# A change to a kernel

A Trainium2 kernel in raw Bass. Each change is traced through the code before it is run; then its result is given, and at the end why.

## The inputs

From the reference program:

~~~python
D_MODEL = 1024
BATCH = 1
SEQ = 512
DEPTH = 2
HEAD_DIM = 64
MIX_WIDTH = D_MODEL
HG_WIDTH = MIX_WIDTH // 4
S5_WIDTH = MIX_WIDTH // 4
ATTN_WIDTH = MIX_WIDTH - HG_WIDTH - S5_WIDTH
HG_HEADS = HG_WIDTH // HEAD_DIM
HG_CHUNK = 16
ATTN_HEADS = ATTN_WIDTH // HEAD_DIM
KV_HEADS = 2
KV_WIDTH = KV_HEADS * HEAD_DIM
Q_BLOCK = 128
ROPE_THETA = 10000.0
GRID_W = 64
S5_CH_PER_GROUP = 16
S5_GROUPS = S5_WIDTH // S5_CH_PER_GROUP
S5_STATE = 64
N_EXPERT_GROUPS = 4
EXPERTS_PER_GROUP = 8
N_EXPERTS = N_EXPERT_GROUPS * EXPERTS_PER_GROUP
TOP_K_IN_GROUP = 2
EXPERT_FF = D_MODEL // 2
MOE_BLOCK = 128
NORM_EPS = 1e-6
IN_SPLITS = (HG_WIDTH, HG_WIDTH, HG_WIDTH, HG_WIDTH, HG_WIDTH, ATTN_WIDTH, KV_WIDTH, KV_WIDTH, S5_WIDTH)
IN_WIDTH = sum(IN_SPLITS)
IN_OFFSETS = tuple(sum(IN_SPLITS[:i + 1]) for i in range(len(IN_SPLITS) - 1))
kernel_name = "hybrid_hgrn2_gqa_s5_hmoe_encoder"
~~~

The reference program's inputs, by name, type and shape:

~~~text
x: float32 [1, 512, 1024]
norm1_g: float32 [2, 1024]
w_in: float32 [2, 1024, 2304]
hgrn_lower_bounds: float32 [2, 2, 256]
hgrn_norm_g: float32 [2, 64]
attn_q_norm_g: float32 [2, 64]
attn_k_norm_g: float32 [2, 64]
s5_a_re: float32 [2, 2, 16, 64]
s5_a_im: float32 [2, 2, 16, 64]
s5_log_dt: float32 [2, 2, 16]
s5_b_re: float32 [2, 2, 16, 64, 16]
s5_b_im: float32 [2, 2, 16, 64, 16]
s5_c_re: float32 [2, 2, 16, 16, 64]
s5_c_im: float32 [2, 2, 16, 16, 64]
s5_d: float32 [2, 256]
s5_w_glu: float32 [2, 256, 256]
s5_b_glu: float32 [2, 256]
w_out: float32 [2, 1024, 1024]
norm2_g: float32 [2, 1024]
router_group_w: float32 [2, 1024, 4]
router_group_b: float32 [2, 4]
router_expert_w: float32 [2, 1024, 32]
router_expert_b: float32 [2, 32]
expert_w_gate: float32 [2, 32, 1024, 512]
expert_w_up: float32 [2, 32, 1024, 512]
expert_w_down: float32 [2, 32, 512, 1024]
final_norm_g: float32 [1024]
~~~

## The kernel

This version passes the check below. Parts that the changes do not touch are left out, as marked.

~~~python
from contextlib import ExitStack
import numpy as np
import concourse.bass as bass
from concourse import mybir
F32 = mybir.dt.float32
I32 = mybir.dt.int32
ALU = mybir.AluOpType
ACT = mybir.ActivationFunctionType
AX = mybir.AxisListType
P = 128
D = 1024
T = 512
L = 2
NB = T // P
KT = D // P
HD = 64
HG = 4
CH = 16
NCH = T // CH
CB = P // CH
QH = 8
# ... lines 22 to 24 left out
SC = 8
NK = T // SC
NPOW = SC + 1
# ... lines 28 to 32 left out
CAP = 64
NOVER = (2 * T) // CAP - 1
NROWS = (NE + NOVER) * CAP
RW = EG + NE
# ... lines 37 to 43 left out
    at, out = 0, {}
# ... lines 45 to 53 left out
PACK, PACK_W = _cols([
    ("lb", L * HG), ("lb_sum", L), ("hgrn_g", 1), ("q_g", 1), ("k_g", 1), ("s5_d", 2), ("b_glu", 2),
    ("router_b", RW), ("router_w", KT * RW), ("w_glu", 2 * 256), ("a_re", DG), ("a_im", DG), ("log_dt", DG)])
# ... lines 57 to 59 left out
def trunk(nc, x_in, w_in, w_out, pack, s5p, gains, wg, wu, wd, consts, out):
    ctx = ExitStack()
    with ctx:
# ... lines 63 to 69 left out
        ring = sb("ring", [P, 6, 4096])
        hbuf = sb("hbuf", [P, 8192])
        x = sb("x", [P, NB, D])
        raw = sb("raw", [P, 9216])
        qd = sb("qd", [P, 2048])
# ... lines 75 to 78 left out
        dec4 = sb("dec4", [P, HG * NCH])
# ... lines 80 to 83 left out
        def cst(name):
            a, n = CONST[name]
            return C[:, a:a + n]
# ... lines 87 to 89 left out
        ident = cst("ident")
        h = hbuf[:, 0:4096].rearrange("p (b d) -> p b d", b=NB)
        hT = hbuf[:, 4096:8192].rearrange("p (k t) -> p k t", k=KT)
        def tile(buf, at, n=T):
            return buf[:, at:at + n]
        Z = [tile(raw, 512 * i) for i in range(HG)]
        hq = [tile(raw, 2048 + 512 * i) for i in range(2)]
        ak = tile(raw, 3072)
        av = raw[:, 3584:4096].rearrange("p (b c) -> p b c", b=NB)
        aq = [tile(raw, 4096 + 512 * i) for i in range(4)]
        hg = [tile(raw, 6144 + 512 * i) for i in range(2)]
        hv = raw[:, 7168:8192].rearrange("p (b c) -> p b c", b=NB)
        uT = [tile(raw, 8192 + 512 * i) for i in range(2)]
        q_dec = [tile(qd, 512 * i) for i in range(HG)]
        k_dec = [ring[:, 4, 2048 + 512 * i:2560 + 512 * i] for i in range(HG)]
        k_end = Z
        ht_e, ht_s, ht_k, ht_f, ht_d0, ht_d1, ht_F, ht_R = (ring[:, 5, 512 * i:512 * i + 512] for i in range(8))
        dec_n = small[:, 0:NCH]
        dec_s = [dec4[:, NCH * i:NCH * i + NCH] for i in range(HG)]
# ... lines 109 to 116 stand in the diff
        o_sb = [ring[:, 2, 1536 + 512 * i:2048 + 512 * i] for i in range(2)]
# ... lines 118 to 124 stand in the diff
        s5 = hbuf[:, 4608:4608 + S5P_W]
        Bt = ring[:, 1, :].rearrange("p (d m) -> p d m", d=DG)
        cosT = ring[:, 0, 0:2048].rearrange("p (d k) -> p d k", d=DG)
        sinT = ring[:, 0, 2048:4096].rearrange("p (d k) -> p d k", d=DG)
        BtT = ring[:, 2, :].rearrange("p (d s c) -> p d s c", d=DG, s=SC)
        T1 = ring[:, 2, 0:2048].rearrange("p (d k) -> p d k", d=DG)
        T2 = ring[:, 2, 2048:4096].rearrange("p (d k) -> p d k", d=DG)
        rho = qd[:, 0:2048].rearrange("p (d k) -> p d k", d=DG)
# ... lines 133 to 135 left out
        Ct = hbuf[:, 0:4608].rearrange("p (d i c) -> p d i c", d=DG, i=NPOW)
        U5 = raw[:, 0:1024].rearrange("p (g k) -> p g k", g=G5)
        Y5 = raw[:, 1024:2048].rearrange("p (g k) -> p g k", g=G5)
        s_tmp = ring[:, 1, :]
        gt = [hbuf[:, 512 * i:512 * i + 512] for i in range(4)]
        yT = [tile(raw, 512 * i) for i in range(2)]
        pw = raw[:, 6144:6144 + 2048]
# ... lines 143 to 152 stand in the diff
        pick = [raw[:, 256 * i:256 * i + 256].rearrange("p (b s) -> p b s", b=NB) for i in range(2)]
        pick_t = raw[:, 512:768].rearrange("p (b s) -> p b s", b=NB)
        x_rows = [raw[:, 1024 + 512 * i:1536 + 512 * i] for i in range(2)]
        rel = [small[:, NB * i:NB * i + NB] for i in range(2)]
        xT = [raw[:, 2048 + 512 * i:2560 + 512 * i].rearrange("p (k c) -> p k c", k=KT) for i in range(2)]
# ... lines 158 to 162 left out
        pb = [ctx.enter_context(nc.psum_tensor(f"bank{i}", [P, 512], F32)) for i in range(8)]
# ... lines 164 to 178 left out
        with nc.Block() as block:
# ... lines 180 to 191 left out
            def _(act):
                act.wait_ge(s_x, 16)
                for b in range(NB):
                    nc.scalar.activation(hbuf[:, D * b:D * b + D], x[:, b, :], ACT.Square,
# ... lines 196 to 198 left out
                nc.scalar.activation(rms, sum_sq, ACT.Sqrt, bias=cst("eps"), scale=1.0 / D).then_inc(s_first, 1)
# ... lines 200 to 204 left out
        names = dict(
            pack="parameters loaded", gain2="norm 2 gain row loaded",
            s5p="S5 parameters loaded", h="DVE: h rows of a block",
            pe="PE: h^T and projection groups", ev_d="DVE: groups evacuated", ev_a="ACT: groups evacuated",
            dve="DVE: own chain", act="ACT: own chain", pool="Pool: own chain",
            lb_e="ACT: lower bound exp", lb="DVE: lower bounds ready",
            sig_e="ACT: exp(-z) or tanh(z/2) of a gate job", sig_r="DVE: that read", q_silu="DVE: silu(q) of a pair",
            q_copy="ACT: silu(q) copied to both halves", f_ready="DVE: forget gates of a head",
            f_split="Pool: scan operands of a head", head="DVE: decayed q, k of a head",
            r_sq="ACT: rope squares", r_y="DVE: rope gained tile", r_pe="PE: rope sums and swap",
            r_rs="ACT: rope rstd", r_done="DVE: rope tile done",
# ... lines 216 to 224 stand in the diff
            dt="ACT: S5 step sizes", ang="Pool: S5 angles", lam="ACT: S5 moduli, sines", den="Pool: S5 denominators",
            inv="DVE: S5 inverse denominators", bc="Pool: S5 Bt^T, then forward Ct", ct="DVE: S5 backward Ct", tab="Pool: S5 rotations",
            kp="PE: S5 kernels of a bank", ke="S5 kernels evacuated", kdiag="DVE: S5 kernel diagonal",
            m5="S5 chunk matrix loaded", rho="Pool: S5 decay rows", bt="PE: Bt of a bank", bt_e="ACT: odd banks of Bt evacuated",
            bt_v="DVE: even banks of Bt evacuated",
            xin="PE: S5 chunk inputs of a quarter", rot="DVE: S5 inputs rotated", z="DVE: S5 quarters scanned",
            zs="PE: S5 states swapped", xs="DVE: S5 states", y5="PE: S5 outputs", y5_e="S5 outputs evacuated",
            y_out="y stored", y_in="y loaded", ge="DVE: gelu argument", gx="ACT: gelu tanh", z5="DVE: gelu",
            glu="PE: GLU products", glx="ACT: GLU tanh", o_c="DVE: o_c of a tile",
            wo="PE: output projection groups", res="DVE: residual added", rms2="ACT: norm 2 root mean squares",
            h2="DVE: h rows", h2t="PE: h^T tiles", h2_d="DVE: h^T evacuated", h2_a="ACT: h^T evacuated",
            rl="PE: router logits", gs="DVE: group logits less maximum", gx2="ACT: group exp",
            sel="DVE: experts selected", sx="ACT: exp of the second's difference", cnt="PE: positions and counts",
            dest="DVE: destinations", oc="DVE: selection chain",
            oh="DVE: selection matrix of a block", over="DVE: weights, overflow blocks", xp="PE: token rows of a block selected",
            xp_e="ACT: token rows evacuated", xt="PE: token rows transposed", xt_e="ACT: transposed rows evacuated",
            gu="PE: gate and up", ee="ACT: tanh(gate/2)", er="DVE: tanh(gate/2) read",
            ec="DVE: expert chain", hid="DVE: hidden rows", ht="PE: hidden transposed", ht_e="DVE: hidden^T evacuated",
            dn="PE: down", ye="ACT: expert rows evacuated", stored="ACT: every expert row stored",
            moe="DVE: MoE residual", rms3="ACT: root mean squares of the next norm")
# ... lines 245 to 247 left out
        def flat(ap):
            return ap.rearrange("p a b -> p (a b)")
        def linker(engine, semaphore):
            at = [0]
            def link(ins):
                at[0] += 1
                ins.then_inc(semaphore, 1)
                engine.wait_ge(semaphore, at[0])
            return link
        NG = KT + 18
# ... lines 258 to 262 left out
        def weights(i):
            width = 512 if i < 4 else 256
            return ring[:, i, 0:8 * width].rearrange("p (k c) -> p k c", k=KT)
        w_o = [ring[:, 4 + i, :].rearrange("p (k c) -> p k c", k=KT) for i in range(2)]
        W_gate = [ring[:, 3 * i, :].rearrange("p (k c) -> p k c", k=KT) for i in range(2)]
        W_up = [ring[:, 3 * i + 1, :].rearrange("p (k c) -> p k c", k=KT) for i in range(2)]
        W_down = [ring[:, 3 * i + 2, :].rearrange("p (k c) -> p k c", k=FT) for i in range(2)]
        LOADS = [0, 0, 0, 0, 1, 1]
        NU = QH * NB
        RTI = [12, 13, 20, 21, 8, 9, 10, 11]
        target = {8: Z[0], 9: Z[1], 10: Z[2], 11: Z[3], 12: hq[0], 13: hq[1], 14: ak,
                  16: aq[0], 17: aq[1], 18: aq[2], 19: aq[3], 20: hg[0], 21: hg[1]}
        rope_x = [ak] + aq
        mixed = hq + aq + uT
# ... lines 277 to 279 left out
        def evac_views(n):
            bank = pb[n % 4 if n >= KT else n]
            if n < KT:
                return hT[:, n, :], bank[:, :]
            if n == 15:
                return flat(av), bank[:, :]
            if n in (22, 23):
                q = 2 * (n - 22)
                return flat(hv[:, q:q + 2, :]), bank[:, :]
            if n >= 24:
                return (uT[n - 24].rearrange("p (t k) -> p t k", t=SC),
# ... lines 291 to 296 stand in the diff
                for r in range(NE * CAP, NROWS, P):
                    n = min(P, NROWS - r)
                    sp.dma_start(ybuf[r:r + n], raw[0:n, 8192:9216]).then_inc(s_zeroed, 16)
            wait_evacuated(sp, 24)
# ... lines 301 to 304 left out
            sp.wait_ge(s["ke_t"], HG)
            for t in range(SC):
                sp.dma_start(U5[C5 * t:C5 * t + C5], u_dram[:, :, t, :].rearrange("g c k -> c g k")).then_inc(s["u_in"], 16)
            sp.wait_ge(s["hs_pe"], HG)
            sp.wait_ge(s["head"], HG)
            sp.wait_ge(s["q_silu"], 4)
            for i in range(2):
                sp.dma_start(ring[:, 4 + i, :], w_out[layer, i]).then_inc(slot[4 + i], 16)
            sp.wait_ge(s["ho"], HG)
            sp.dma_start(s5, s5p[layer]).then_inc(s["s5p"], 16)
            sp.wait_ge(s["kdiag"], 1)
            for t in range(SC):
                rows = slice(C5 * t, C5 * t + C5)
                sp.dma_start(M5[rows, :, C5 * t:P].rearrange("p g (i c) -> p g i c", c=C5),
                             Kf[:, :, 0:SC - t, :]).then_inc(s["m5"], 16)
                if t:
                    sp.dma_start(M5[rows, :, 0:C5 * t].rearrange("p g (i c) -> p g i c", c=C5),
# ... lines 322 to 385 left out
        def tensor_program(pe, layer):
            mm, tr = nc.tensor.matmul, nc.tensor.transpose
            def rope(j):
                pe.wait_ge(s["r_sq"], j + 1)
                if j:
                    pe.wait_ge(s["r_rs"], j)
                    pe.wait_ge(s["r_done"], j)
                mm(pb[6][:, :], cst("head_ones"), rope_sq[j], start=True, stop=True)
                pe.wait_ge(s["r_y"], j + 1)
                mm(pb[7][:, :], cst("rope_swap"), rope_x[j], start=True, stop=True).then_inc(s["r_pe"], 1)
            for b in range(NB):
                pe.wait_ge(s["h"], b + 1)
                for n in range(KT):
# ... lines 399 to 401 left out
            wait_evacuated(pe, KT - 2)
            wait_evacuated(pe, KT - 1)
            loaded = pe.snap(layer * 16 + 16)
            for n in range(KT, NG):
                i, c = (n - KT) // 4, P * ((n - KT) % 4)
# ... lines 407 to 409 left out
                if n >= KT + 4:
                    wait_evacuated(pe, n - 4)
                bank = pb[n % 4]
                if n == 15:
                    for b in range(NB):
                        for k in range(KT):
                            last = mm(bank[:, P * b:P * b + P], hT[:, k, P * b:P * b + P], w[:, k, c:c + P],
                                      start=(k == 0), stop=(k == KT - 1))
                elif n in (22, 23):
                    for half in range(2):
                        b = 2 * (n - 22) + half
                        for k in range(KT):
                            last = mm(bank[:, 256 * half:256 * half + 256], hT[:, k, P * b:P * b + P],
                                      w[:, k, 256:512], start=(k == 0), stop=(k == KT - 1))
                else:
                    for k in range(KT):
                        last = mm(bank[:, :], w[:, k, c:c + P], hT[:, k, :], start=(k == 0), stop=(k == KT - 1))
# ... lines 427 to 430 left out
            def hgrn_in(hh):
                pe.wait_ge(s["head"], hh + 1)
# ... lines 433 to 436 left out
                else:
                    pe.wait_ge(s["kv_e"], NB * hh)
                    pe.wait_ge(s["hs_m"], hh)
# ... lines 440 to 442 left out
                for b in range(NB):
                    t = slice(P * b, P * b + P)
                    mm(pb[5][:, t], k_dec[hh][0:HD, t], q_dec[hh][0:HD, t], start=True, stop=True)
                    last = mm(pb[6][:, t], k_dec[hh][HD:P, t], q_dec[hh][HD:P, t], start=True, stop=True)
                last.then_inc(s["hs_pe"], 1)
                pe.wait_ge(s["ke_e"], hh + 1)
                kT = k_endT[hh % 2]
# ... lines 450 to 478 stand in the diff
            hgrn_out(0)
            hgrn_in(2)
            hgrn_out(1)
# ... lines 482 to 502 stand in the diff
                pe.wait_ge(s["pt_e"], u + 1)
# ... lines 504 to 526 stand in the diff
                    last = tr(pb[T_BANK[u % 3]][:, P * j:P * j + P], p_sb[u % 3][:, P * j:P * j + P], ident)
                last.then_inc(s["pt"], 1)
                if u >= 1:
                    values(u - 1)
            values(NU - 1)
            def projected(n, tiles, bank):
                b, half = divmod(n, 2)
                for k in tiles:
                    last = mm(bank[:, :], mixed[k][:, P * b:P * b + P], w_o[half][:, k, :],
# ... lines 536 to 541 left out
            pe.wait_ge(s["o_a"], 2)
            pe.wait_ge(s["o_b"], 4)
            pe.wait_ge(s["ex"], NU)
            pe.wait_ge(s["pt_e"], NU)
# ... lines 546 to 563 left out
            for q in range(8):
# ... lines 565 to 568 left out
                for dg in range(4 * q, 4 * q + 4):
                    zero_power, i0 = (SC - 1, 0) if dg < G5 else (0, 1)
                    last = mm(pb[(q + 2) % 6][0:C5, P * (dg % 4):P * (dg % 4) + P], BtT[:, dg, zero_power, :],
# ... lines 572 to 643 left out
            def pick_rows(e, par):
# ... lines 645 to 648 left out
                for b in range(NB):
                    for half in range(2):
                        rows = h[:, b, :].rearrange("p (q k) -> p k q", k=KT)[:, 4 * half:4 * half + 4, :]
# ... lines 652 to 734 left out
        def scalar_program(act, layer):
            A = nc.scalar.activation
            link = linker(act, s["act"])
            eps = cst("eps")
            act.dma_start(pk[:, :], pack[layer]).then_inc(s["pack"], 16)
            def evacuate(n):
# ... lines 741 to 743 left out
                to, of = evac_views(n)
                A(to, of, ACT.Copy).then_inc(s["ev_a"], 1)
# ... lines 746 to 749 left out
            A(lbs[:, 0:8], lbs[:, 0:8], ACT.Exp).then_inc(s["lb_e"], 1)
            act.wait_ge(s["h"], NB)
            A(pv_dt, pcol("log_dt"), ACT.Exp).then_inc(s["dt"], 1)
# ... lines 753 to 760 left out
            def sig_exp(j):
# ... lines 762 to 765 left out
                if 2 <= j < 6:
                    A(ht_e, jobs[j], ACT.Exp, scale=-1.0).then_inc(s["sig_e"], 1)
                else:
                    A(ht_e, jobs[j], ACT.Tanh, scale=0.5).then_inc(s["sig_e"], 1)
            def q_copies(p):
                act.wait_ge(s["q_silu"], p + 1)
                for i in range(2):
                    for half in range(2):
                        A(q_dec[2 * p + i][HD * half:HD * half + HD, :], hq[p][HD * i:HD * i + HD, :],
                          ACT.Copy, scale=0.5).then_inc(s["q_copy"], 1)
            def rope_square(j):
# ... lines 777 to 779 left out
                A(rope_sq[j], rope_x[j], ACT.Square).then_inc(s["r_sq"], 1)
            def rope_rstd(j):
                act.wait_ge(s["r_pe"], j + 1)
                link(A(rope_sq[j], pb[6][:, :], ACT.Ln, bias=eps, scale=1.0 / HD))
                A(rope_sq[j], rope_sq[j], ACT.Exp, scale=-0.5).then_inc(s["r_rs"], 1)
# ... lines 785 to 810 left out
            def hgrn_copies(hh):
# ... lines 812 to 814 left out
                if hh >= 2:
                    act.wait_ge(s["kv"], NB * (hh - 1))
                A(k_endT[hh % 2], pb[0][:, :], ACT.Copy).then_inc(s["ke_e"], 1)
                if hh >= 2:
                    act.wait_ge(s["state"], hh - 1)
                A(dec_sb[hh % 2], dec_s[hh][:, None, :].broadcast_to([P, HD, NCH]), ACT.Copy).then_inc(s["dec"], 1)
                act.wait_ge(s["kv"], NB * hh + NB)
# ... lines 822 to 849 stand in the diff
                    act.wait_ge(s["pt"], u - 2)
# ... lines 851 to 856 stand in the diff
                if u >= 3:
                    act.wait_ge(s["pv"], u - 2)
                A(pT_sb[u % 3], pb[T_BANK[u % 3]][:, :], ACT.Copy).then_inc(s["pt_e"], 1)
                if u + 2 < NU:
                    probs(u + 2)
                if u % (2 * NB) == 1 and u > 1:
                    pair = u // (2 * NB) - 1
                    act.wait_ge(s["pv"], 2 * NB * (pair + 1))
                    A(aq[pair], pb[4 + pair % 2][:, :], ACT.Copy).then_inc(s["o_b"], 1)
            act.wait_ge(s["pv"], NU)
            A(aq[3], pb[5][:, :], ACT.Copy).then_inc(s["o_b"], 1)
            for q in range(1, 8, 2):
                act.wait_ge(s["bt"], q + 1)
                A(flat(Bt[:, 4 * q:4 * q + 4, :]), pb[q % 6][:, :], ACT.Copy).then_inc(s["bt_e"], 1)
            for q in range(8):
                act.wait_ge(s["kp"], q + 1)
                to = (Kf if q < 4 else Kb)[:, 4 * (q % 4):4 * (q % 4) + 4, :, :].rearrange("p g i c -> p (g i c)")
                A(to, pb[(q + 2) % 6][0:C5, :], ACT.Copy).then_inc(s["ke"], 1)
            act.wait_ge(s["y5"], 1)
            for i in range(2):
                A(flat(Y5[:, 8 * i:8 * i + 8, :]), pb[4 + i][:, :], ACT.Copy).then_inc(s["y5_e"], 1)
            for i in range(2):
                act.wait_ge(s["ge"], i + 1)
                A(gt[i], gt[i], ACT.Tanh, scale=float(np.sqrt(2.0 / np.pi))).then_inc(s["gx"], 1)
            for i in range(2):
                act.wait_ge(s["glu"], i + 1)
                A(gt[i], pb[i][:, :], ACT.Tanh, scale=0.25, bias=small[:, 56 + i:57 + i]).then_inc(s["glx"], 1)
            A(small[:, 63:64], eps, ACT.Sqrt)
            for b in range(NB):
                act.wait_ge(s["res"], 2 * NB + 2 * b + 2)
                ins = A(h[:, b, :], x[:, b, :], ACT.Square, accum_out=sum_sq[:, b:b + 1])
            link(ins)
            A(rms, sum_sq, ACT.Sqrt, bias=eps, scale=1.0 / D).then_inc(s["rms2"], 1)
            for k in range(1, KT, 2):
                act.wait_ge(s["h2t"], k + 1)
                A(hT[:, k, :], pb[k][:, :], ACT.Copy).then_inc(s["h2_a"], 1)
            act.wait_ge(s["gs"], 1)
            A(rt[1][:, 0:16], rt[1][:, 0:16], ACT.Exp).then_inc(s["gx2"], 1)
            act.wait_ge(s["sel"], 1)
            A(small[:, 32:36], small[:, 28:32], ACT.Exp).then_inc(s["sx"], 1)
            def rows_in(e, par):
# ... lines 898 to 901 left out
                A(x_rows[par], pb[par][:, :], ACT.Copy).then_inc(s["xp_e"], 1)
            def turned(e, par):
# ... lines 904 to 907 left out
                A(xT[par].rearrange("p (h k) c -> p k h c", h=2), pb[7][:, :].rearrange("p (k h c) -> p k h c", k=4, h=2),
                  ACT.Copy).then_inc(s["xt_e"], 1)
            def gate_exp(e, par):
# ... lines 911 to 914 left out
                A(e_e[0:CAP, :], pb[2 + par][0:CAP, :], ACT.Tanh, scale=0.5).then_inc(s["ee"], 1)
            def rows(e, par, before):
                done, stored = act.snap(e + 1), act.snap(before * 32)
                row = act.snap(e * CAP)
                act.wait_ge(s["dn"], done)
                act.wait_ge(y_out[par], stored)
                A(y_sb[par], pb[5 + par][:, :], ACT.Copy, scale=0.5).then_inc(s["ye"], 1)
# ... lines 922 to 958 left out
            A(small[:, 63:64], eps, ACT.Sqrt).then_inc(s["stored"], 1)
            for b in range(NB):
                act.wait_ge(s["moe"], 2 * b + 2)
                ins = A(hbuf[:, D * b:D * b + D], x[:, b, :], ACT.Square, accum_out=sum_sq[:, b:b + 1])
            link(ins)
            A(rms, sum_sq, ACT.Sqrt, bias=eps, scale=1.0 / D).then_inc(s["rms3"], 1)
        (pv_dt, pv_lr, pv_r, pv_rc, pv_rho, pv_rho8, pv_sin, pv_cos, pv_fr, pv_fi) = ss
        def vector_program(dve, layer):
            V = nc.vector
            TS, TT, STT = V.tensor_scalar, V.tensor_tensor, V.scalar_tensor_tensor
# ... lines 969 to 973 left out
            def evacuate(n):
# ... lines 975 to 977 left out
                to, of = evac_views(n)
                V.tensor_copy(to, of).then_inc(s["ev_d"], 1)
# ... lines 980 to 982 left out
            for n in range(0, KT, 2):
                evacuate(n)
            dve.wait_ge(s["pack"], 16)
            lb = pcol("lb").rearrange("p (l h) -> p l h", l=L)
            link(TT(lbs[:, 8:12], lb[:, 0, :], lb[:, 1, :], ALU.max))
            for j in range(L):
                ins = TT(lbs[:, 4 * j:4 * j + 4], lb[:, j, :], lbs[:, 8:12], ALU.subtract)
            ins.then_inc(s["lb"], 1)
# ... lines 991 to 1013 left out
            def gate_chain(hh):
# ... lines 1015 to 1025 left out
                dve.wait_ge(s["f_split"], hh + 1)
                V.tensor_tensor_scan(out=ht_F[0:HD, :], data0=ht_d0[0:HD, :], data1=ht_d1[0:HD, :], initial=0.0,
                                     op0=ALU.mult, op1=ALU.add)
                link(V.tensor_tensor_scan(out=ht_F[HD:P, ::-1], data0=ht_d0[HD:P, ::-1], data1=ht_d1[HD:P, ::-1],
                                          initial=0.0, op0=ALU.mult, op1=ALU.add))
# ... lines 1031 to 1039 stand in the diff
                TT(k_end[hh].rearrange("p (c t) -> p c t", t=CH), k_dec[hh].rearrange("p (c t) -> p c t", t=CH),
                   dec_n[:, :, None].broadcast_to([P, NCH, CH]), ALU.mult)
                dve.wait_ge(s["q_copy"], 8)
                TT(q_dec[hh], q_dec[hh], ht_F, ALU.mult).then_inc(s["head"], 1)
                dve.wait_ge(s["head"], hh + 1)
# ... lines 1045 to 1047 left out
            def rope_turn(j):
                dve.wait_ge(s["r_pe"], j + 1)
                TT(rope_t, pb[7][:, :], cst("sin"), ALU.mult)
                link(TT(rope_x[j], rope_x[j], cst("cos"), ALU.mult))
                link(TT(rope_x[j], rope_x[j], rope_t, ALU.add))
                dve.wait_ge(s["r_rs"], j + 1)
                TT(rope_x[j], rope_x[j], rope_sq[j], ALU.mult).then_inc(s["r_done"], 1)
                dve.wait_ge(s["r_done"], j + 1)
# ... lines 1056 to 1079 left out
            def masked_scores(hh):
                dve.wait_ge(s["hs_pe"], hh + 1)
                if hh >= 2:
                    dve.wait_ge(s["ho"], hh - 1)
                if hh == 0:
                    dve.wait_ge(s["pe"], NG)
                mask = [cst(m)[:, None, :].broadcast_to([P, NB, P]) for m in ("mask_f", "mask_b")]
                b4 = lambda ap: ap.rearrange("p (b t) -> p b t", b=NB)
                TT(b4(sc_t), b4(pb[5][:, :]), mask[0], ALU.mult)
                link(TT(b4(sc_a[hh % 2]), b4(pb[6][:, :]), mask[1], ALU.mult))
                TT(sc_a[hh % 2], sc_a[hh % 2], sc_t, ALU.add).then_inc(s["hs_m"], 1)
                dve.wait_ge(s["hs_m"], hh + 1)
            def states(hh):
                dve.wait_ge(s["kv_e"], NB * hh + NB)
                dve.wait_ge(s["dec"], hh + 1)
# ... lines 1095 to 1116 stand in the diff
                    dve.wait_ge(s["ex"], u - 2)
                link(V.reduce_max(p_max[u % 3], pb[S_BANK[u % 3]][:, :], AX.X))
                TS(p_bias[u % 3], p_max[u % 3], -SCALE, None, ALU.mult).then_inc(s["mx"], 1)
            def head_norm(p):
                dve.wait_ge(s["ho_r"], p + 1)
                link(STT(out=o_sb[p], in0=o_sb[p], scalar=pcol("hgrn_g"), in1=o_rs[p], op0=ALU.mult, op1=ALU.mult))
                STT(out=hq[p], in0=o_sb[p], scalar=0.5, in1=hg[p], op0=ALU.mult, op1=ALU.mult).then_inc(s["o_a"], 1)
            row_max(0)
            row_max(1)
            for u in range(NU):
                dve.wait_ge(s["ex"], u + 1)
                link(V.reciprocal(p_inv[u % 3], p_sum[u % 3]))
# ... lines 1129 to 1136 stand in the diff
                xs = x[:, b, 512 * half:512 * half + 512]
                TT(xs, xs, bank[:, :], ALU.add).then_inc(s["res"], 1)
            def early(n):
                residual(n, pb[6 + n % 2], n + 1)
            dve.wait_ge(s["pv"], NU)
            dve.wait_ge(s["bc"], 1)
            back = slice(G5, DG)
            ct_b = Ct[:, back, :, :]
            ct_t = ring[:, 3, 0:G5 * NPOW * C5].rearrange("p (d i c) -> p d i c", d=G5, i=NPOW)
            c_re, c_im = (s5[:, S5P[n][0]:S5P[n][0] + DG * C5].rearrange("p (d c) -> p d c", d=DG) for n in ("c_re", "c_im"))
            def power(w):
                return w[:, ::-1, back].rearrange("p i d -> p d i")[:, :, :, None].broadcast_to([P, G5, NPOW, C5])
            def value(v):
                return v[:, back, :][:, :, None, :].broadcast_to([P, G5, NPOW, C5])
            TT(ct_b, power(A3), value(c_re), ALU.mult)
            early(0)
            link(TT(ct_t, power(A4), value(c_im), ALU.mult))
# ... lines 1154 to 1157 left out
            for q in range(0, 8, 2):
                dve.wait_ge(s["bt"], q + 1)
                V.tensor_copy(flat(Bt[:, 4 * q:4 * q + 4, :]), pb[q % 6][:, :]).then_inc(s["bt_v"], 1)
            dve.wait_ge(s["kp"], 8)
            dve.wait_ge(s["tab"], 1)
            for q in range(4):
                dve.wait_ge(s["xin"], q + 1)
                r = slice(8 * q, 8 * q + 8)
# ... lines 1166 to 1171 left out
                V.tensor_tensor_scan(out=flat(T2[:, r, :]), data0=flat(rho[:, r, :]), data1=flat(T1[:, r, :]), initial=0.0,
# ... lines 1173 to 1181 left out
            for q in range(4):
                r = slice(8 * q, 8 * q + 8)
                dve.wait_ge(s["zs"], q + 1)
                link(TT(T2[:, r, :], pb[q][:, :].rearrange("p (d k) -> p d k", d=8), sinT[:, r, :], ALU.mult))
                ins = TT(T2[:, r, :], T1[:, r, :], T2[:, r, :], ALU.subtract)
            ins.then_inc(s["xs"], 1)
# ... lines 1188 to 1224 left out
            for b in range(NB):
                ins = TT(logits[:, b, :], pb[b][:, 0:RW], pcol("router_b"), ALU.add)
# ... lines 1227 to 1266 left out
            for j, hot in enumerate((hot1, hot2)):
                link(TT(mine, far, hot, ALU.mult))
                link(V.tensor_reduce(out=col[5 + j], in_=mine, axis=AX.X, op=ALU.add))
                ins = TS(rel[j], col[5 + j], float(CAP), None, ALU.add)
# ... lines 1271 to 1286 left out
            for j in range(2):
                ins = V.tensor_copy(dest_i[:, NB * j:NB * j + NB], col[5 + j])
            ins.then_inc(s["dest"], 1)
# ... lines 1290 to 1314 left out
            def hidden_t(e, par):
# ... lines 1316 to 1319 left out
                V.tensor_copy(flat(hidT[par]), pb[4][:, 0:FT * CAP]).then_inc(s["ht_e"], 1)
# ... lines 1321 to 1355 left out
        def pool_program(pool, layer):
            G = nc.gpsimd
            TS, TT = G.tensor_scalar, G.tensor_tensor
            link = linker(pool, s["pool"])
            def scan_operands(hh):
                pool.wait_ge(s["f_ready"], hh + 1)
                if hh:
                    pool.wait_ge(s["head"], hh)
# ... lines 1364 to 1418 left out
            TS(flat(sinT), flat(sinT), cst("sign"), None, ALU.mult).then_inc(s["tab"], 1)
# ... lines 1420 to 1426 left out
            for n in (1, 2, 4):
                lo, hi = slice(1, n + 1), slice(n + 1, 2 * n + 1)
# ... lines 1429 to 1450 left out
            pool.wait_ge(s["r_done"], 5)
            for n in range(NB * HG):
                hh, b = divmod(n, NB)
                if n >= 4:
                    pool.wait_ge(s["kv"], n - 3)
                TT(v_blk[b].rearrange("p (c v) -> p c v", c=CB),
                   hv[:, b, HD * hh:HD * hh + HD][:, None, :].broadcast_to([P, CB, HD]),
                   cst("chunk_of")[:, :, None].broadcast_to([P, CB, HD]), ALU.mult).then_inc(s["vb"], 1)
            def sp(name):
# ... lines 1460 to 1466 stand in the diff
            q0, q1, q2 = (d3(s_tmp[:, 512 * i:512 * i + 512]) for i in range(3))
            link(TT(q0, b_re, fi, ALU.mult))
            link(TT(q1, b_im, fi, ALU.mult))
            link(TT(q2, b_im, fr, ALU.mult))
# ... lines 1471 to 1474 left out
            for to, a_, b_, sub in ((A1, ("is_re", Wr), ("is_im", Wi), False), (A2, ("is_im", Wr), ("is_re", Wi), True),
                                    (A3, ("is_re", Wr), ("is_im", Wi), True), (A4, ("is_im", Wr), ("is_re", Wi), False)):
                t = s_tmp[:, 0:NPOW * DG]
                link(TS(w2(to), w2(a_[1]), cst(a_[0]), None, ALU.mult))
                link(TS(t, w2(b_[1]), cst(b_[0]), None, ALU.mult))
                link(TT(w2(to), w2(to), t, ALU.subtract if sub else ALU.add))
            link(TS(w2(A4), w2(A4), -1.0, None, ALU.mult))
# ... lines 1482 to 1486 left out
                    w = w.rearrange("p i d -> p d i")[:, :, :, None].broadcast_to([P, G5, n, C5])
                    v = val[:, dg, :][:, :, None, :].broadcast_to([P, G5, n, C5])
                    link(TT(tmp_ if k else to, w, v, ALU.mult))
                return TT(to, to, tmp_, ALU.add)
# ... lines 1491 to 1501 stand in the diff
            pool.wait_ge(s_zeroed, ZEROINGS * 16)
            pool.wait_ge(s["stored"], 1)
            for b in range(NB):
                for i in (b, NB + b):
                    G.indirect_dma_start(out=hbuf[:, D * i:D * i + D], out_offset=None, in_=ybuf,
                                         in_offset=bass.IndirectOffsetOnAxis(ap=dest_i[:, i:i + 1], axis=0)
                                         ).then_inc(s_gathered[b], 16)
        with nc.Fori(0, L) as layer:
# ... lines 1510 to 1528 left out
        with nc.Block() as block:
            @block.vector
            def _(dve):
                dve.wait_ge(s_gain1, 16 * (L + 1))
# ... lines 1533 to 1543 left out
def constants():
# ... lines 1545 to 1548 left out
    p = np.arange(P)[:, None]
    q = np.arange(P)[None, :]
    put("ident", p == q)
    same = (p // CH) == (q // CH)
    put("mask_f", same & (p <= q))
    put("mask_b", same & (p >= q))
    put("head_ones", (p // HD) == (q // HD))
# ... lines 1556 to 1560 left out
    freqs = np.power(np.float32(10000.0), -np.arange(pairs, dtype=np.float32) / np.float32(pairs)).astype(np.float32)
    t = np.arange(T)
    ang = np.concatenate([(t // grid).astype(np.float32)[:, None] * freqs, (t % grid).astype(np.float32)[:, None] * freqs], 1)
    by_row = ang.astype(np.float32)[:, (np.arange(P) % HD) // 2].T
    put("cos", np.cos(by_row))
    put("sin", np.sin(by_row))
    put("chunk_start", np.where(p < HD, t[None, :] % CH == 0, t[None, :] % CH == CH - 1))
    put("chunk_of", (p // CH) == np.arange(CB)[None, :])
    put("group_id", np.arange(EG)[None, :] - BIG)
    put("expert_id", np.arange(NE)[None, :] - BIG)
    put("expert_row", np.arange(NE)[None, :] * CAP)
    put("far_row", (NE - 1) * CAP - np.arange(NE)[None, :] * CAP)
    put("chunk_end", np.arange(1, 8)[None, :] * CAP)
    put("over_id", np.arange(NOVER)[None, :])
    put("slot_id", np.arange(CAP)[None, :])
# ... lines 1576 to 1578 left out
    put("eps", EPS)
    return c
def kernel(**inputs):
    import concourse.bacc as bacc
    from concourse.bass_utils import run_bass_kernel_spmd
    a = {k: np.asarray(v) for k, v in inputs.items()}
    f = np.ascontiguousarray
# ... lines 1586 to 1595 stand in the diff
        pack[:, :, at:at + n] = value
    bounds = a["hgrn_lower_bounds"].reshape(L, 2, HG, HD).transpose(1, 3, 0, 2).reshape(P, L * HG)
    put("lb", bounds[None])
    put("lb_sum", np.array([[0.0] + [1.0 if 1 <= j <= l else 0.0 for j in range(1, L)] for l in range(L)])[:, None, :])
    twice = lambda v: np.concatenate([v, v], axis=1)[:, :, None]
# ... lines 1601 to 1603 left out
    put("s5_d", a["s5_d"].reshape(L, 2, P).transpose(0, 2, 1))
    put("b_glu", a["s5_b_glu"].reshape(L, 2, P).transpose(0, 2, 1))
    put("router_b", np.concatenate([a["router_group_b"], a["router_expert_b"]], axis=1)[:, None, :])
    rw = np.concatenate([a["router_group_w"], a["router_expert_w"]], axis=2).reshape(L, KT, P, RW)
    put("router_w", rw.transpose(0, 2, 1, 3).reshape(L, P, KT * RW))
    put("w_glu", a["s5_w_glu"].reshape(L, 2, P, 256).transpose(0, 2, 1, 3).reshape(L, P, 512))
    both = lambda v: np.concatenate([v, v], axis=1)
    put("a_re", both(a["s5_a_re"].transpose(0, 3, 1, 2).reshape(L, HD, DG)))
    put("a_im", both(a["s5_a_im"].transpose(0, 3, 1, 2).reshape(L, HD, DG)))
    put("log_dt", a["s5_log_dt"].reshape(L, 1, DG))
    s5p = np.zeros((L, P, S5P_W), np.float32)
    def put5(name, value):
        at, n = S5P[name]
        s5p[:, :, at:at + n] = np.concatenate([value, value], axis=1)
    for part in ("re", "im"):
        put5("b_" + part, a["s5_b_" + part].transpose(0, 3, 1, 2, 4).reshape(L, HD, DG * C5))
        put5("c_" + part, a["s5_c_" + part].transpose(0, 4, 1, 2, 3).reshape(L, HD, DG * C5))
    rows = np.concatenate([np.stack([a["norm1_g"], a["norm2_g"]], axis=1).reshape(2 * L, D), a["final_norm_g"][None]])
    gains = f(np.broadcast_to(rows[:, None, :], (2 * L + 1, P, D)))
    arrays = {
        "x_in": f(a["x"].reshape(T, D)), "w_in": w_in, "w_out": w_out, "pack": pack, "s5p": s5p, "gains": gains,
        "wg": f(a["expert_w_gate"].reshape(L * NE, D, FF)),
        "wu": f(a["expert_w_up"].reshape(L * NE, D, FF)), "wd": f(a["expert_w_down"].reshape(L * NE, FF, D)),
# ... lines 1627 to 1630 left out
    out = nc.dram_tensor("out", (T, D), F32, kind="ExternalOutput").ap()
    trunk(nc, *args, out)
    r = run_bass_kernel_spmd(nc, [arrays], core_ids=[0])
    return np.asarray(r.results[0]["out"]).reshape(1, T, D)
~~~

## The check

Each version is built for the chip and then run in the instruction-level simulator with its race detector on. The run must end, and the outputs must be finite and agree with the reference within bounds. A version can fail by a data race, a semaphore race, a deadlock, NaN or inf, wrong values, a read of memory that it has not written, or a refusal by the build. The simulator fills memory that was never written with NaN and refuses most reads of bytes that still belong to an earlier tile.

## Change 1, to the kernel above

~~~diff
--- before.py
+++ after.py
@@ -109,8 +109,8 @@
         two = lambda a, c: [ap.rearrange("p (v c) -> p v c", c=NCH) for ap in (a, c)]
         kv_sb = two(hbuf[:, 0:2048], ring[:, 3, 0:2048])
         dec_sb = two(hbuf[:, 2048:4096], ring[:, 3, 2048:4096])
-        st_sb = two(hbuf[:, 4096:6144], ring[:, 1, 0:2048])
-        v_blk = [hbuf[:, 6144:6656], hbuf[:, 6656:7168], ring[:, 1, 2048:2560], ring[:, 1, 2560:3072]]
+        st_sb = [hbuf[:, 4096:6146], ring[:, 1, 0:2050]]
+        v_blk = [hbuf[:, 6400:6912]] + [ring[:, 1, 2050 + 512 * i:2562 + 512 * i] for i in range(3)]
         k_endT = [hbuf[:, 7168 + 512 * i:7680 + 512 * i] for i in range(2)]
         sc_a = [ring[:, 2, 512 * i:512 * i + 512] for i in range(2)]
         sc_t = ring[:, 2, 1024:1536]
@@ -118,7 +118,6 @@
         o_rs = [ring[:, 2, 2560 + 512 * i:3072 + 512 * i] for i in range(2)]
         rope_sq = [ring[:, 1, 512 * i:512 * i + 512] for i in range(5)]
         rope_t = ring[:, 1, 2560:3072]
-        k_dup = [tile(qd, 1024 + 512 * i) for i in range(2)]
         p_sb = [ring[:, 3, 512 * i:512 * i + 512] for i in range(3)]
         pT_sb = [ring[:, 3, 1536 + 512 * i:2048 + 512 * i] for i in range(3)]
         p_sum, p_max, p_bias, p_inv = ([small[:, 4 * k + i:4 * k + i + 1] for i in range(3)] for k in range(4))
@@ -143,10 +142,10 @@
         Wr = gB[:, 320:320 + NPOW * DG].rearrange("p (i d) -> p i d", i=NPOW)
         Wi = gB[:, 608:608 + NPOW * DG].rearrange("p (i d) -> p i d", i=NPOW)
         W_t = gB[:, 896:1024].rearrange("p (i d) -> p i d", i=4)
-        A1 = pw[:, 576:864].rearrange("p (i d) -> p i d", i=NPOW)
-        A2 = pw[:, 864:1152].rearrange("p (i d) -> p i d", i=NPOW)
-        A3 = pw[:, 1152:1440].rearrange("p (i d) -> p i d", i=NPOW)
-        A4 = pw[:, 1440:1728].rearrange("p (i d) -> p i d", i=NPOW)
+        A1 = pw[:, 1024:1312].rearrange("p (i d) -> p i d", i=NPOW)
+        A2 = pw[:, 1312:1600].rearrange("p (i d) -> p i d", i=NPOW)
+        A3 = pw[:, 1600:1888].rearrange("p (i d) -> p i d", i=NPOW)
+        A4 = hbuf[:, 6656:6944].rearrange("p (i d) -> p i d", i=NPOW)
         ss = [gB[:, 32 * i:32 * i + 32] for i in range(10)]
         pv_den = pcol("log_dt")
         rt = [qd[:, 160 * i:160 * i + 160] for i in range(12)]
@@ -216,9 +215,9 @@
             ke_t="PE: k_end transposed", ke_e="ACT: k_end^T evacuated", hs_pe="PE: HGRN scores",
             hs_m="DVE: HGRN scores masked", vb="Pool: chunk-spread v", kv="PE: chunk k v of a block",
             kv_e="ACT: chunk k v evacuated", dec="Pool: decay rows", state="DVE: chunk states",
-            ho="PE: HGRN outputs of a head", ho_b="ACT: backward output copied", ho_s="DVE: HGRN output of a pair",
+            ho="PE: HGRN outputs of a head", ho_s="ACT: HGRN output of a pair",
             ho_q="ACT: HGRN squares", ho_m="PE: HGRN square sums", ho_r="ACT: HGRN rstd", o_a="DVE: o_a of a pair",
-            k_dup="ACT: k^T halves duplicated", qk="PE: attention scores", mx="DVE: row maxima",
+            qk="PE: attention scores", mx="DVE: row maxima",
             ex="ACT: probabilities", pn="DVE: probabilities scaled", pt="PE: probabilities transposed",
             pt_e="ACT: transposed probabilities evacuated", pv="PE: attention output of a unit",
             o_b="ACT: o_b of a pair", u_out="u stored", u_in="u by chunk loaded",
@@ -291,6 +290,7 @@
                         bank[:, :].rearrange("p (k t) -> p t k", t=SC))
             return target[n], bank[:, :]
         X_BANK = [(pb[4], pb[5]), (pb[0], pb[1]), (pb[2], pb[3]), (pb[4], pb[5])]
+        O_BANK, M_BANK = (pb[7], pb[4]), (pb[7], pb[5])
         S_BANK, T_BANK = (0, 1, 6), (2, 3, 7)
         def sync_program(sp, layer):
             with sp.If(layer < 1):
@@ -450,29 +450,21 @@
                 for b in range(NB):
                     pe.wait_ge(s["vb"], NB * hh + b + 1)
                     v = v_blk[b]
-                    mm(pb[b][0:HD, :], kT[:, P * b:P * b + HD], v, start=True, stop=True)
-                    rev = v.rearrange("p (c v) -> p c v", c=CB)[:, ::-1, :]
-                    mm(pb[NB - 1 - b][HD:P, :].rearrange("p (c v) -> p c v", c=CB), kT[:, P * b + HD:P * b + P], rev,
-                       start=True, stop=True).then_inc(s["kv"], 1)
+                    mm(pb[b][:, :], kT[:, P * b:P * b + P], v, start=True, stop=True).then_inc(s["kv"], 1)
             def hgrn_out(hh):
                 pe.wait_ge(s["hs_m"], hh + 1)
                 pe.wait_ge(s["state"], hh + 1)
                 if hh == 0:
                     pe.wait_ge(s["r_done"], 5)
-                if hh == 2:
-                    pe.wait_ge(s["ho_s"], 1)
-                rows = slice(HD * (hh % 2), HD * (hh % 2) + HD)
+                out = O_BANK[hh // 2][HD * (hh % 2):HD * (hh % 2) + HD, :]
                 q, st = q_dec[hh], st_sb[hh % 2]
                 for b in range(NB):
-                    mm(pb[7][rows, P * b:P * b + P], hv[:, b, HD * hh:HD * hh + HD], sc_a[hh % 2][:, P * b:P * b + P],
+                    mm(out[:, P * b:P * b + P], hv[:, b, HD * hh:HD * hh + HD], sc_a[hh % 2][:, P * b:P * b + P],
                        start=True, stop=False)
                     for c in range(CB * b, CB * b + CB):
                         t = slice(CH * c, CH * c + CH)
-                        if c < NCH - 1:
-                            last = mm(pb[4][rows, t], st[HD:P, :, NCH - 2 - c], q[HD:P, t], start=True, stop=True)
-                        if c > 0:
-                            last = mm(pb[7][rows, t], st[0:HD, :, c - 1], q[0:HD, t],
-                                      start=False, stop=(c % CB == CB - 1))
+                        last = mm(out[:, t], st[:, c + 1:c + 2 + NCH * (HD - 1):NCH], q[:, t],
+                                  start=False, stop=(c % CB == CB - 1))
                 last.then_inc(s["ho"], 1)
             hgrn_in(0)
             hgrn_in(1)
@@ -482,21 +474,24 @@
             hgrn_in(3)
             hgrn_out(2)
             hgrn_out(3)
-            pe.wait_ge(s["hs_m"], HG)
-            for p in range(2):
+            def head_sums(p):
                 pe.wait_ge(s["ho_q"], p + 1)
-                mm(pb[5 + p][:, :], cst("head_ones"), o_rs[p], start=True, stop=True).then_inc(s["ho_m"], 1)
+                if p == 0:
+                    pe.wait_ge(s["ho_s"], 1)
+                else:
+                    pe.wait_ge(s["hs_m"], HG)
+                mm(M_BANK[p][:, :], cst("head_ones"), o_rs[p], start=True, stop=True).then_inc(s["ho_m"], 1)
             def scores(u):
                 a, b = divmod(u, NB)
                 if u == 0:
                     pe.wait_ge(s["kv_e"], NB * HG)
-                    pe.wait_ge(s["k_dup"], 4)
+                    pe.wait_ge(s["r_done"], 5)
                 if u == 2:
-                    pe.wait_ge(s["ho_r"], 2)
+                    pe.wait_ge(s["hs_m"], HG)
                 if u >= 3:
                     pe.wait_ge(s["ex"], u - 2)
                 r = slice(HD * (a % 2), HD * (a % 2) + HD)
-                mm(pb[S_BANK[u % 3]][:, :], aq[a // 2][r, P * b:P * b + P], k_dup[a // 4][r, :],
+                mm(pb[S_BANK[u % 3]][:, :], aq[a // 2][r, P * b:P * b + P], ak[r, :],
                    start=True, stop=True).then_inc(s["qk"], 1)
             def values(u):
                 a, b = divmod(u, NB)
@@ -504,23 +499,26 @@
                 pair = a // 2
                 if u == 0:
                     pe.wait_ge(s["ho_s"], 2)
+                if u == 2 * NB:
                     pe.wait_ge(s["ho_r"], 2)
                 if u % (2 * NB) == 0 and pair >= 2:
                     pe.wait_ge(s["o_b"], pair - 1)
                 r = slice(HD * (a % 2), HD * (a % 2) + HD)
-                kv = a // 4
+                kv = a % 2
                 for j in range(NB):
                     last = mm(pb[4 + pair % 2][r, P * b:P * b + P], av[:, j, HD * kv:HD * kv + HD],
                               pT_sb[u % 3][:, P * j:P * j + P], start=(j == 0), stop=(j == NB - 1))
                 last.then_inc(s["pv"], 1)
             scores(0)
+            head_sums(0)
             scores(1)
+            head_sums(1)
             for u in range(NU):
                 if u + 2 < NU:
                     scores(u + 2)
                 pe.wait_ge(s["pn"], u + 1)
                 if u == 2:
-                    pe.wait_ge(s["ho_s"], 2)
+                    pe.wait_ge(s["ho_r"], 2)
                 if u >= 3:
                     pe.wait_ge(s["pt_e"], u - 2)
                 for j in range(NB):
@@ -822,28 +820,23 @@
                 for b in range(NB):
                     A(kv_sb[hh % 2][:, :, CB * b:CB * b + CB], pb[b][:, :].rearrange("p (c v) -> p v c", c=CB),
                       ACT.Copy).then_inc(s["kv_e"], 1)
-            def pair_copy(p):
+            def pair_out(p):
                 act.wait_ge(s["ho"], 2 * p + 2)
-                A(o_sb[p][:, 0:T - CH], pb[4][:, 0:T - CH], ACT.Copy).then_inc(s["ho_b"], 1)
+                A(o_rs[p], O_BANK[p][:, :], ACT.Square).then_inc(s["ho_q"], 1)
+                A(o_sb[p], O_BANK[p][:, :], ACT.Copy).then_inc(s["ho_s"], 1)
+            def head_rstd():
+                for p in range(2):
+                    act.wait_ge(s["ho_m"], p + 1)
+                    ins = A(o_rs[p], M_BANK[p][:, :], ACT.Ln, bias=eps, scale=1.0 / HD)
+                link(ins)
+                for p in range(2):
+                    A(o_rs[p], o_rs[p], ACT.Exp, scale=-0.5).then_inc(s["ho_r"], 1)
             hgrn_copies(0)
             hgrn_copies(1)
             hgrn_copies(2)
-            pair_copy(0)
+            pair_out(0)
             hgrn_copies(3)
-            act.wait_ge(s["ho_s"], 1)
-            A(o_rs[0], o_sb[0], ACT.Square).then_inc(s["ho_q"], 1)
-            pair_copy(1)
-            act.wait_ge(s["ho_s"], 2)
-            A(o_rs[1], o_sb[1], ACT.Square).then_inc(s["ho_q"], 1)
-            act.wait_ge(s["r_done"], 5)
-            for kv in range(2):
-                for half in range(2):
-                    A(k_dup[kv][HD * half:HD * half + HD, :], ak[HD * kv:HD * kv + HD, :],
-                      ACT.Copy).then_inc(s["k_dup"], 1)
-            for p in range(2):
-                act.wait_ge(s["ho_m"], p + 1)
-                link(A(o_rs[p], pb[5 + p][:, :], ACT.Ln, bias=eps, scale=1.0 / HD))
-                A(o_rs[p], o_rs[p], ACT.Exp, scale=-0.5).then_inc(s["ho_r"], 1)
+            pair_out(1)
             def probs(u):
                 act.wait_ge(s["mx"], u + 1)
                 if u >= 3:
@@ -851,6 +844,7 @@
                 A(p_sb[u % 3], pb[S_BANK[u % 3]][:, :], ACT.Exp, bias=p_bias[u % 3], scale=SCALE,
                   accum_out=p_sum[u % 3]).then_inc(s["ex"], 1)
             probs(0)
+            head_rstd()
             probs(1)
             for u in range(NU):
                 act.wait_ge(s["pt"], u + 1)
@@ -1031,9 +1025,12 @@
                 V.tensor_copy(dec_n[0:HD, :], ht_F[0:HD, CH - 1::CH])
                 V.tensor_copy(dec_n[HD:P, :], ht_F[HD:P, 0::CH])
                 V.tensor_copy(dec_s[hh][0:HD, :], ht_F[0:HD, CH - 1::CH])
-                V.tensor_copy(dec_s[hh][HD:P, :], ht_F[HD:P, T - CH::-CH])
+                V.tensor_copy(dec_s[hh][HD:P, :], ht_F[HD:P, 0::CH])
                 link(V.reciprocal(ht_R, ht_F))
                 V.memset(dec_s[hh][:, 0:1], 0.0)
+                V.memset(dec_s[hh][:, NCH - 1:NCH], 0.0)
+                V.memset(dec_n[0:HD, NCH - 1:NCH], 0.0)
+                link(V.memset(dec_n[HD:P, 0:1], 0.0))
                 if hh == 0:
                     dve.wait_ge(s["pe"], NG if False else KT + 1)
                 link(TT(k_dec[hh], ht_k, ht_R, ALU.mult))
@@ -1095,22 +1092,22 @@
                 if hh >= 2:
                     dve.wait_ge(s["ho"], hh - 1)
                 i = hh % 2
-                V.tensor_tensor_scan(out=flat(st_sb[i]), data0=flat(dec_sb[i]), data1=flat(kv_sb[i]), initial=0.0,
-                                     op0=ALU.mult, op1=ALU.add).then_inc(s["state"], 1)
-            def pair_sum(p):
-                dve.wait_ge(s["ho_b"], p + 1)
-                V.tensor_copy(o_sb[p][:, T - CH:T], pb[7][:, T - CH:T])
-                TT(o_sb[p][:, 0:T - CH], o_sb[p][:, 0:T - CH], pb[7][:, 0:T - CH], ALU.add).then_inc(s["ho_s"], 1)
+                if hh < 2:
+                    V.memset(st_sb[i][0:HD, 0:2], 0.0)
+                    V.memset(st_sb[i][HD:P, NCH * HD:NCH * HD + 2], 0.0)
+                n, dec, kv = NCH * HD, flat(dec_sb[i]), flat(kv_sb[i])
+                V.tensor_tensor_scan(out=st_sb[i][0:HD, 2:n + 2], data0=dec[0:HD, :], data1=kv[0:HD, :], initial=0.0,
+                                     op0=ALU.mult, op1=ALU.add)
+                V.tensor_tensor_scan(out=st_sb[i][HD:P, n - 1::-1], data0=dec[HD:P, ::-1], data1=kv[HD:P, ::-1],
+                                     initial=0.0, op0=ALU.mult, op1=ALU.add).then_inc(s["state"], 1)
             masked_scores(0)
             states(0)
             masked_scores(1)
             states(1)
             masked_scores(2)
             states(2)
-            pair_sum(0)
             masked_scores(3)
             states(3)
-            pair_sum(1)
             def row_max(u):
                 dve.wait_ge(s["qk"], u + 1)
                 if u >= 3:
@@ -1129,8 +1126,8 @@
                 TS(p_sb[u % 3], p_sb[u % 3], p_inv[u % 3], None, ALU.mult).then_inc(s["pn"], 1)
                 if u + 2 < NU:
                     row_max(u + 2)
-                if u < 2:
-                    head_norm(u)
+                if u in (2, 3):
+                    head_norm(u - 2)
             def residual(n, bank, done):
                 b, half = divmod(n, 2)
                 dve.wait_ge(s["wo"], done)
@@ -1460,7 +1457,7 @@
                 a, n = S5P[name]
                 return s5[:, a:a + n]
             pool.wait_ge(s["s5p"], 16)
-            pool.wait_ge(s["o_a"], 2)
+            pool.wait_ge(s["ho"], HG)
             d3 = lambda ap: ap.rearrange("p (d c) -> p d c", d=DG)
             b_re, b_im, c_re, c_im = (d3(sp(n)) for n in ("b_re", "b_im", "c_re", "c_im"))
             fr, fi = (a[:, :, None].broadcast_to([P, DG, C5]) for a in (pv_fr, pv_fi))
@@ -1491,11 +1488,11 @@
             forward, backward = slice(0, G5), slice(G5, DG)
             t8 = s_tmp[:, 0:G5 * SC * C5].rearrange("p (d i c) -> p d i c", d=G5, i=SC)
             t9 = s_tmp[:, 0:G5 * NPOW * C5].rearrange("p (d i c) -> p d i c", d=G5, i=NPOW)
+            pool.wait_ge(s["o_a"], 2)
             link(times(BtT[:, forward, :, :], forward, 0, SC, True, A1, A2, b_re, b_im, t8))
             times(BtT[:, backward, :, :], backward, 0, SC, False, A1, A2, b_re, b_im, t8).then_inc(s["bc"], 1)
             pool.wait_ge(s["bc"], 1)
             times(Ct[:, forward, :, :], forward, 0, NPOW, False, A3, A4, c_re, c_im, t9).then_inc(s["bc"], 1)
-            pool.wait_ge(s["qk"], NU)
             link(G.tensor_copy(rho, pv_rho8[:, :, None].broadcast_to([P, DG, NK])))
             G.memset(rho[:, :, 0], 0.0).then_inc(s["rho"], 1)
             pool.wait_ge(s["dest"], 1)
@@ -1586,10 +1583,12 @@
     w = a["w_in"].reshape(L, KT, P, 2304)
     head = lambda at, i: np.arange(at + HD * i, at + HD * i + HD)
     z = np.concatenate([np.concatenate([head(768, i), head(1024, i)]) for i in range(HG)])
-    order = [z, np.concatenate([np.arange(0, 256), np.arange(1792, 2048)]), np.arange(1280, 1792),
+    heads = np.concatenate([head(0, i) for pair in range(4) for i in (pair, pair + 4)])
+    order = [z, np.concatenate([np.arange(0, 256), np.arange(1792, 2048)]), 1280 + heads,
              np.concatenate([np.arange(512, 768), np.arange(256, 512)]), np.arange(2048, 2304)]
     w_in = f(np.concatenate([w[..., o].transpose(0, 2, 1, 3).reshape(L, P, -1) for o in order], axis=2))
-    w_out = f(a["w_out"].reshape(L, KT, P, 2, 512).transpose(0, 3, 2, 1, 4).reshape(L, 2, P, 4096))
+    mixed = np.concatenate([np.arange(256), 256 + heads, np.arange(768, 1024)])
+    w_out = f(a["w_out"][:, mixed].reshape(L, KT, P, 2, 512).transpose(0, 3, 2, 1, 4).reshape(L, 2, P, 4096))
     pack = np.zeros((L, P, PACK_W), np.float32)
     def put(name, value):
         at, n = PACK[name]
~~~

### Trace

1. Hunks in order.
- `st_sb` becomes flat, 2050 wide (hbuf 4096:6146, ring 1 0:2050). `v_blk` goes to hbuf 6400:6912 and ring 1 2050:3586.
- `k_dup` is dropped.
- A1..A3 go to pw 1024:1888, that is raw 7168:8032. A4 goes to hbuf 6656:6944.
- Names: `ho_b` and `k_dup` leave, and `ho_s` becomes an ACT count.
- `O_BANK` = (7, 4), `M_BANK` = (7, 5).
- PE: one kv matmul per block, one state matmul per chunk, `head_sums`, scores from `ak`, kv = a % 2, moved waits.
- ACT: `pair_out`, `head_rstd`.
- DVE: backward decay unreversed, three extra memsets, two scans, `pair_sum` gone, `head_norm` at u = 2, 3.
- Pool: `o_a` wait moved later, `ho` wait put first, `qk` wait removed.
- Host: head order permuted in `w_in` and `w_out`.

2. kv layout. `mm(pb[b][:, :], kT[:, P*b:P*b+P], v)` has K = 128, M = 128, N = 512, one bank. Rows 0:64 are forward and rows 64:128 backward, both in natural chunk order. Bank b is written only in trip b now; ACT waits `kv` NB*hh+NB before copying all four. For bank 0, `ke_e` hh+1 precedes the write, so the transposed k_end has left it.

3. Forward scan. Output index is 2 + 32v + c. The reader takes `st[:, c+1 : c+2+NCH*63 : NCH]`, 64 elements, at index c+1+32v, which is the state after chunk c-1. Does c = 0 read something nonzero? For v = 0 it is index 1, set by `memset(st_sb[i][0:HD, 0:2])`. For v = 5 it is index 161, v = 4's chunk 31. There dec is 0 through `dec_s[hh][:, NCH-1:NCH]`, and kv is 0 because `dec_n[0:HD, NCH-1:NCH]` zeroes k_end of chunk 31. So it is zero. At chunk 0, `dec_s[:, 0:1]` = 0 restarts the scan.

4. Backward scan. `out=st_sb[i][HD:P, n-1::-1]` runs 2047 down to 0 with reversed inputs, so st[32v+c] is the state after chunks 31..c. `dec_s[HD:P] = ht_F[HD:P, 0::CH]` is chunk c's whole backward decay in natural order, matching. The reader's index 32v+c+1 is chunk c+1. For c = 31, v = 63 it is index 2048, covered by the memset of 2048:2050; the slice ends at 2049, inside 2050. For c = 31, v = 10 it is index 352, chunk 0 of v = 11. Decay 0 and kv 0 from `memset(dec_n[HD:P, 0:1])` give zero. Both directions then sum correctly with K = 128 against `q[:, t]`.

5. Are the memsets ordered with their neighbours? `link(V.reciprocal(...))` follows the dec copies and waits, so the copies have ended. The last memset is linked before k_end reads dec_n; VectorE is strict FIFO. In `states`, the pads are disjoint from both scans (rows 0:64 columns 0:2 against 2:2050; rows 64:128 columns 2048:2050 against 0:2048). `state` sits on the last instruction. Pads written at hh 0 and 1 survive for hh 2 and 3: v_blk[1] starts at 2050 and the hbuf one at 6400. Each scan's two inputs start in one quadrant.

6. PSUM accumulation. Per block, the score matmul has start=True, then eight start=False chunk matmuls. The Trainium skill's PSUM page says first_mm clears bits over the bank and the written quadrants, data untouched. Block 1's start therefore harms only block 0's bits, and block 0 is complete. Heads 0 and 1 use different quadrants of bank 7; heads 2 and 3 those of bank 4. No group is cut in the middle.

7. Bank 7. The rope swap uses it; `hgrn_out(0)` waits `r_done` 5. ACT reads it after `ho` 2. With the `ho_s` wait at hh == 2 gone, does PE write bank 7 early? Heads 2 and 3 write bank 4. The next bank 7 write is `head_sums(0)`, behind `ho_q` 1 and `ho_s` 1. Then Ln reads it, and the first transpose there is u = 2, behind `ho_r` 2. Ordered throughout.

8. Banks 4, 5 and 6. ACT reads bank 4 in `pair_out(1)`; `values(0)` waits `ho_s` 2, and the Square precedes that Copy. Bank 5: `head_sums(1)` waits `hs_m` 4, its Ln precedes `ho_r`, and `values(8)` waits `ho_r` 2. Bank 6: scores(2) waits `hs_m` 4. Banks 0 and 1 wait `kv_e` 16.

9. Does the new interleaving deadlock? PE: scores 0, sums 0 (needs ACT `pair_out(0)`), scores 1, sums 1 (needs `pair_out(1)`, issued before any probs). ACT: probs(0) needs `mx` 1, which needs only `qk` 1; `head_rstd` needs `ho_m` 2, before which PE needs nothing from after probs(0). DVE reaches `head_norm(0)` at u = 2 after `ex` 3; ACT has passed `head_rstd` by then. PE at u = 2 wants `pn` 3 and `ho_r` 2, both available. `pair_out(0)` before `hgrn_copies(3)` needs out(1), which PE issues before in(3). No cycle appears.

10. `head_rstd`: one link follows both Ln operations; ACT is strict FIFO, so both are finished before either Exp. DVE reads o_sb[1] having waited only for `ho_r` 2; the Copy into o_sb[1] is earlier on ACT, and the Exp that raises `ho_r` comes after it. Covered by that queue.

11. Attention heads. Pair i holds heads i and i+4. Rows 0:64 use kv head 0 and rows 64:128 kv head 1, which `ak[r, :]` and `kv = a % 2` follow. The old mapping was head // 4, the same grouping. `1280 + heads` permutes the input columns and `256 + heads` the matching output rows; rope and gain do not vary with head. `ak` is final behind `r_done` 5.

12. Memory moves. The Pool wait `ho` >= 4 comes before A1..A3 overwrite hv, whose PE readers end with `ho` and whose other reader is Pool itself. hg, raw 6144:7168, is still read by `head_norm`, and no printed A array touches it now. A4 overlaps v_blk[0] at 6656:6912; all kv matmuls precede `ho` 4. The s5 block seems to end at 6656 (four parts of 512), just below A4. s_tmp covers ring 1, where st_sb[1] and v_blk are dead by `ho` 4. BtT covers o_sb and o_rs, and `o_a` 2 stands before it. DVE reads A4 after `bc` 1.

13. The removed `qk` wait: rho covers qd, where only q_dec remains after `k_dup` goes; `ho` 4 closes those reads. v_blk's gate against hT readers is in left-out lines, but the old tiles covered hbuf 6144:7168, containing the new one. The ring 1 growth to 3586 lies in weights slot 1, whose last group is n = 15. The waits for `k_dup`, `ho_b` and old `ho_s` are all removed or remapped in the printed lines.

14. No fault emerged. The riskiest access is Pool's early write of A1..A4 and s_tmp while attention starts, closed by `pool.wait_ge(s["ho"], HG)`; next is the boundary read at index 32v+1, closed by the dec_s, dec_n and pad memsets. What remains is unseen users of pw or hbuf 6656. The forecast is that it passes.

Verdict before the run: it passes the check (chance of passing: 87 in 100).

### Result

The version passed the check.

## Why change 1 passed

A near version failed with a data race:

~~~text
PsumBankConflict: PSUM bank conflict (core 0): PE WRITE(bank7) and the earlier PE WRITE(bank7) both use PSUM bank 7, partitions 0-31, and nothing orders them: the earlier instruction is PE instruction #260 and engine PE is only synchronized with PE instructions through #246. PSUM collision: two Tensor Engine matmuls from different row tiles (stationary operands at SBUF partitions 64 and 0, tiling mode 64x64) write the same PSUM bank quadrant (partitions 0-63 and 0-63) without ordering. The PE array runs different row tiles of one tiling mode concurrently; on trn2 this is NRT error 1004 (PSUM_COLLISION) at 4 or more fp32 columns per matmul and silently wrong sums at 1-2 columns.
[cut]
~~~

From that version to this one:

~~~diff
--- before.py
+++ after.py
@@ -463,7 +463,6 @@
                        start=True, stop=False)
                     for c in range(CB * b, CB * b + CB):
-                        rows = slice(HD if c == 0 else 0, HD if c == NCH - 1 else P)
                         t = slice(CH * c, CH * c + CH)
-                        last = mm(out[:, t], st[rows, c + 1:c + 2 + NCH * (HD - 1):NCH], q[rows, t],
+                        last = mm(out[:, t], st[:, c + 1:c + 2 + NCH * (HD - 1):NCH], q[:, t],
                                   start=False, stop=(c % CB == CB - 1))
                 last.then_inc(s["ho"], 1)
@@ -1029,6 +1028,8 @@
                 V.tensor_copy(dec_s[hh][HD:P, :], ht_F[HD:P, 0::CH])
                 link(V.reciprocal(ht_R, ht_F))
-                V.memset(dec_s[hh][0:HD, 0:1], 0.0)
-                V.memset(dec_s[hh][HD:P, NCH - 1:NCH], 0.0)
+                V.memset(dec_s[hh][:, 0:1], 0.0)
+                V.memset(dec_s[hh][:, NCH - 1:NCH], 0.0)
+                V.memset(dec_n[0:HD, NCH - 1:NCH], 0.0)
+                link(V.memset(dec_n[HD:P, 0:1], 0.0))
                 if hh == 0:
                     dve.wait_ge(s["pe"], NG if False else KT + 1)
@@ -1092,4 +1093,7 @@
                     dve.wait_ge(s["ho"], hh - 1)
                 i = hh % 2
+                if hh < 2:
+                    V.memset(st_sb[i][0:HD, 0:2], 0.0)
+                    V.memset(st_sb[i][HD:P, NCH * HD:NCH * HD + 2], 0.0)
                 n, dec, kv = NCH * HD, flat(dec_sb[i]), flat(kv_sb[i])
                 V.tensor_tensor_scan(out=st_sb[i][0:HD, 2:n + 2], data0=dec[0:HD, :], data1=kv[0:HD, :], initial=0.0,
@@ -1485,4 +1489,5 @@
             t8 = s_tmp[:, 0:G5 * SC * C5].rearrange("p (d i c) -> p d i c", d=G5, i=SC)
             t9 = s_tmp[:, 0:G5 * NPOW * C5].rearrange("p (d i c) -> p d i c", d=G5, i=NPOW)
+            pool.wait_ge(s["o_a"], 2)
             link(times(BtT[:, forward, :, :], forward, 0, SC, True, A1, A2, b_re, b_im, t8))
             times(BtT[:, backward, :, :], backward, 0, SC, False, A1, A2, b_re, b_im, t8).then_inc(s["bc"], 1)
~~~

The easiest place to break is the state product in `hgrn_out`, which adds both scan directions into one PSUM bank. This version always takes `st[:, c + 1:c + 2 + NCH * (HD - 1):NCH], q[:, t]`: 128 contraction rows, so every matmul in `hgrn_out` spans all rows of the array.

The near version cut `rows` to HD:P at c = 0 and to 0:HD at c = NCH - 1. Those two have K = 64 and M = 64, with stationary operands at partitions 64 and 0. The message reports that shape: tiling mode 64x64, bank 7, partitions 0-63 twice. Only head 0 writes that half of bank 7 in `hgrn_out`, so the pair is likely its c = 0 and c = 31; of the two writes the message numbers only the earlier, #260. The deciding rule stands in the message and on the PSUM page: different row tiles may not write one bank quadrant at once.

Full rows are right only because the cut-away halves now contribute zero. For v = 0 forward and v = 63 backward the pad memsets supply it. For other v the read lands on a neighbour's chunk 31 or chunk 0, where the decay is zeroed in `dec_s` and the kv term through `dec_n`.

On a chip. No chip run of this version is shown, and a pass in the simulator leaves that open.

The trace in hindsight. The forecast was right. Steps 3 and 4 decided the values: indices 1, 161, 2048 and 352 recount correctly, and each holds zero. Step 6 checked has_written bits and quadrants but never asked about row tiles, the hazard the near version hit; step 4's "K = 128" closes it without naming it.

Step 1, false: "three extra memsets". The change adds five: one on `dec_s`, two on `dec_n`, two on `st_sb`; step 5 does treat the pads.

Steps 12 and 13 rested in part on left-out lines (users of pw and hbuf, the gate on `v_blk`). The pass settles those doubts for the simulator only.

To carry over. When matmuls accumulating into one PSUM bank quadrant slice their contraction rows at edge iterations, check whether the slices form different row tiles. If full rows replace them, check that every newly included element is written and zero, in both the pads and the neighbours' slots.
